# Two attention and MLP layers plus a looped 16-head attention layer

A Trainium2 kernel in raw Bass, and a series of changes to it. Each change is traced through the code, then its result is given.

The kernel runs two attention-plus-MLP layers and then a 16-head attention layer in four trips of a hardware loop, each trip handling four heads. The weight stream lands in `raw`, and the scalar and vector engines split each unit into a high part `wh` and a low part `wl`, which the tensor engine multiplies as three products, mostly into the PSUM banks `acc`. `evac` copies row tile 0 of a group on the scalar engine and row tile 1 on the vector engine, counted by `ev_act` and `ev_dve`. Attention maps pass from scores in `pair` through mask and maximum (vector), exponential (scalar), transposes in `ptp` and products in `acc[2]` and `acc[3]`. Every hand-over between engines is an explicit semaphore wait.

## The inputs

The reference program's inputs, by name, type and shape:

~~~text
x: float32 [1, 256, 1024]
attn_norm: float32 [2, 1024]
mlp_norm: float32 [2, 1024]
mlp_w1: float32 [2, 1024, 4096]
mlp_w2: float32 [2, 4096, 1024]
ab_w_in: float32 [1, 1024, 2912]
ab_b_forget: float32 [1, 8]
a_kv_norm: float32 [1, 256]
a_w_uk: float32 [1, 256, 8, 48]
a_w_uv: float32 [1, 256, 8, 64]
a_kidx_norm: float32 [1, 64]
ab_w_out: float32 [1, 1024, 1024]
c_w_in: float32 [1, 1024, 1840]
c_b_gate: float32 [1, 48]
c_pe_k: float32 [1, 32, 64]
c_pe_v: float32 [1, 32, 64]
c_cmp_k_w1: float32 [1, 2048, 128]
c_cmp_k_w2: float32 [1, 128, 64]
c_cmp_v_w1: float32 [1, 2048, 128]
c_cmp_v_w2: float32 [1, 128, 64]
c_w_out: float32 [1, 1024, 1024]
final_norm: float32 [1024]
l0_norm_g_2: float32 [1024]
l0_w_in_2: float32 [1024, 8192]
l0_q_norm_g_2: float32 [64]
l0_k_norm_g_2: float32 [64]
l0_lam_q1_2: float32 [64]
l0_lam_k1_2: float32 [64]
l0_lam_q2_2: float32 [64]
l0_lam_k2_2: float32 [64]
l0_head_norm_g_2: float32 [128]
l0_w_out_2: float32 [2048, 1024]
l1_norm_g_2: float32 [1024]
l1_w_in_2: float32 [1024, 4096]
l1_lam_re_2: float32 [128, 64]
l1_lam_im_2: float32 [128, 64]
l1_log_dt_2: float32 [128]
l1_b_re_2: float32 [128, 64, 16]
l1_b_im_2: float32 [128, 64, 16]
l1_c_re_2: float32 [128, 16, 64]
l1_c_im_2: float32 [128, 16, 64]
l1_d_2: float32 [2048]
l1_w_glu_2: float32 [2048, 2048]
l1_b_glu_2: float32 [2048]
l1_w_out_2: float32 [2048, 1024]
~~~

## The kernel

This version passes the check below. Parts that the changes do not touch are left out, as marked.

~~~python
from contextlib import ExitStack
import numpy as np
import concourse.bass as bass
from concourse import mybir
F32 = mybir.dt.float32
F32R = mybir.dt.float32r
ALU = mybir.AluOpType
ACT = mybir.ActivationFunctionType
AX = mybir.AxisListType
P = 128
SEQ = 256
T = SEQ // P
D = 1024
KD = D // P
DFF = 4096
HD = 64
ROPE = 16
HALF = ROPE // 2
SCALE = HD ** -0.5
EPS = 1e-6
NEG = -1e30
PICKED = -3e38
A_HEADS = B_HEADS = IDX_HEADS = 8
KV_RANK = 256
NOPE = HD - ROPE
AB_W = (512, 256, 16, 512, 64, 8, 512, 512, 512, 8)
(AQ, ACKV, AKR, AQI, AKI, AWI, BQ, BK, BV, BF, AB_IN) = np.cumsum((0,) + AB_W).tolist()
N_KEEP = 64
C_HEADS = 16
CG = 2
HPG = C_HEADS // CG
C_W = (1024, 128, 128, 128, 128, 128, 128, 48)
(CQ, CKC, CVC, CKS, CVS, CKW, CVW, CGL, C_IN) = np.cumsum((0,) + C_W).tolist()
CMP_LEN, CMP_STRIDE = 32, 16
N_CMP = (SEQ - CMP_LEN) // CMP_STRIDE + 1
NJ = CMP_LEN // 2
L_HEADS = 16
L_SCALE = SCALE * HD
BRANCH = 2048
VDIM = 128
LAM_0 = 0.8 - 0.6
STEPS = 4
HPS = L_HEADS // STEPS
UW = 1024
RAW = 5
SPLIT = 4
LEAD = 3
GW = 512
U_AB = 0
U_KV = U_AB + 4 * 6
U_ABO = U_KV + 2
U_M0 = U_ABO + 8
FT = DFF // P
U_C = U_M0 + 2 * FT
U_CMP = U_C + 4 * 4
U_CO = U_CMP + 4
U_M1 = U_CO + 8
U_L = U_M1 + 2 * FT
UPS = 20
UNITS = U_L + UPS * STEPS
TPP, PASSES = 10, 3
assert UPS % RAW == UPS % SPLIT == 0 and 2 * TPP == UPS and TPP * PASSES == FT - 2
G_AB, G_KV, G_ABO, G_C, G_CO, G_L = 0, 6, 8, 10, 14, 16
def left(g):
    return g - min(max(g - G_ABO, 0), 2) - min(max(g - G_CO, 0), 2)
H_AB, H_M0, H_C, H_M1, H_F = 4, 8, 12, 16, 18
H_END = H_F + 4 * STEPS
KEYS = P + SEQ
C_ID = 0
C_TRI = C_ID + P
C_CAUS = C_TRI + P
C_DIST = C_CAUS + KEYS
C_COS = C_DIST + KEYS
C_SIN = C_COS + T * HALF
C_CB = C_SIN + T * HALF
C_CM = C_CB + T * N_CMP
C_BM = C_CM + T * N_CMP
C_SEL = C_BM + HPG
C_SLOPE = C_SEL + B_HEADS * P
C_ALL = C_SLOPE + L_HEADS
G_ATTN0, G_MLP0, G_ATTN1, G_MLP1, G_L0, G_KVN = 0, 8, 16, 24, 32, 40
PE_K, PE_V, W2K, W2V = 42, 58, 74, 138
GQ, GK = 202, 203
COL_ALL = 204
R_W = (8, 64, 48, 64, 64, 64, 64, 128, 1024)
# ... lines 86 to 110 left out
class Chain:
    def __init__(self, eng, sem):
        self.eng, self.sem, self.n = eng, sem, 0
    def link(self, *instructions):
        for ins in instructions:
            ins.then_inc(self.sem, 1)
            self.n += 1
        self.eng.wait_ge(self.sem, self.n)
def at(n, i=None, per=0):
    return n if i is None else i * per + n
def program(nc, x, stream, consts_d, cols_d, rows_d, out, stop=6):
    LIMIT = {1: U_M0, 2: U_C, 3: U_M1, 4: U_L, 5: U_L, 6: UNITS}[stop] + LEAD
    H_AT = {1: H_AB, 2: H_M0, 3: H_C, 4: H_M1, 5: H_F, 6: H_END}[stop]
    with ExitStack() as ctx:
        def sb(name, shape, dt=F32):
            return ctx.enter_context(nc.sbuf_tensor(name, shape, dt))
        def sem(name):
            return ctx.enter_context(nc.semaphore(name))
# ... lines 129 to 134 left out
        Y = sb("Y", [P, T, AB_IN])
        QK = sb("QK", [P, 21, SEQ])
# ... lines 137 to 164 left out
        acc = [ctx.enter_context(nc.psum_tensor(f"acc{i}", [P, 512], F32)) for i in range(4)]
        pair = [ctx.enter_context(nc.psum_tensor(f"pair{i}", [P, 512], F32)) for i in range(2)]
        ptp = ctx.enter_context(nc.psum_tensor("ptp", [P, 512], F32))
        misc = ctx.enter_context(nc.psum_tensor("misc", [P, 512], F32))
# ... lines 169 to 199 left out
        TK = ((0, 0, P), (1, P, SEQ))
        def rope_tab(c, heads):
            v = cst[:, c:c + T * HALF].rearrange("p (t d) -> p t d", t=T)
            return v.unsqueeze(2).broadcast_to([P, T, heads, HALF])
        def heads_of(ap, n):
            return ap.rearrange("p t (h d) -> p t h d", h=n)
        def ss(n):
            return st[:, 2 * n:2 * n + 2]
        def rr(n):
            return st[:, 64 + 2 * n:64 + 2 * n + 2]
        N_A0, N_M0, N_A1, N_M1, N_F, N_L = range(6)
        S_CKV, S_KI = 6, 7
        r2 = st[:, 128:130]
        def mm3(out_, ah, al, bh, bl, start, stop_):
            nc.tensor.matmul(out_, ah, bh, start=start, stop=False, skip_group_check=True)
            nc.tensor.matmul(out_, ah, bl, start=False, stop=False, skip_group_check=True)
            return nc.tensor.matmul(out_, al, bh, start=False, stop=stop_, skip_group_check=True)
        def pe_group(pe, g, u0, n, w, k0=0, block_b=None, i=None, free=None):
            for uu in range(n):
                u = u0 + uu
                pe.wait_ge(w_lo, at(u + 1, i, UPS))
                if uu == 0 and free is not None:
                    free()
                elif uu == 0 and g >= 2:
                    pe.wait_ge(ev_act, left(g - 1))
                    pe.wait_ge(ev_dve, left(g - 1))
                if block_b is not None:
                    pe.wait_ge(lo_out, 4 * block_b + uu + 1)
                for kk in range(2):
                    k = k0 + 2 * uu + kk
                    for t in range(T):
                        ts = slice(t * P, (t + 1) * P)
                        ws = slice(kk * GW, kk * GW + w)
                        last = mm3(acc[2 * (g % 2) + t][:, 0:w], xh[:, k, ts], xl[:, k, ts],
                                   wh[:, u % SPLIT, ws], wl[:, u % SPLIT, ws],
                                   uu == 0 and kk == 0, uu == n - 1 and kk == 1)
                last.then_inc(w_used, 1)
        def pe_turn_block(pe, b, src):
            for cc in range(4):
                q = 4 * b + cc
                if q >= 2:
                    pe.wait_ge(lo_out, q - 1)
                for c in range(2):
                    for t in range(T):
                        f = (2 * cc + c) * P
                        last = nc.tensor.transpose(pair[q % 2][:, c * SEQ + t * P:c * SEQ + (t + 1) * P],
                                                   src[:, t, f:f + P], ident)
                last.then_inc(turned, 1)
        def pe_turn_z(pe, z, blocks):
            for c, tiles in enumerate(blocks):
                for t in range(T):
                    last = nc.tensor.transpose(pair[z % 2][:, c * SEQ + t * P:c * SEQ + (t + 1) * P],
                                               tiles[t], ident)
            last.then_inc(z_turned, 1)
        def pe_scores(m, qi, ki, half, keys=None, moff=0):
            b = slice(64 * half, 64 * half + 64)
            for t, k0, nk in TK:
                last = nc.tensor.matmul(pair[m % 2][:, k0:k0 + nk], QK[b, qi, t * P:(t + 1) * P],
                                        QK[b, ki, 0:nk], start=True, stop=keys is None,
                                        skip_group_check=True)
                if keys is not None:
                    last = nc.tensor.matmul(pair[m % 2][:, k0:k0 + nk], keys[0], keys[1][:, 0:nk],
                                            start=False, stop=True, skip_group_check=True)
            last.then_inc(scored, 1)
        def pe_turn_p(src):
            for t, k0, nk in TK:
                for s in range(nk // P):
                    a = k0 + s * P
                    last = nc.tensor.transpose(ptp[:, a:a + P], src[:, a:a + P], ident)
            return last
        def pe_pv(dst, src, v, w):
            for t, k0, nk in TK:
                for s in range(nk // P):
                    a = k0 + s * P
                    last = nc.tensor.matmul(dst[:, t * w:(t + 1) * w], src[:, a:a + P], v(s),
                                            start=s == 0, stop=s == nk // P - 1, skip_group_check=True)
            return last
        def act_split(act, u, i=None):
            if u >= LIMIT:
                return
            act.wait_ge(landed[u % RAW], at(16 * (u // RAW + 1), i, 16 * UPS // RAW))
            if u >= SPLIT:
                act.wait_ge(w_used, at(u - SPLIT + 1, i, UPS))
            nc.scalar.activation(wh[:, u % SPLIT, :], raw[:, u % RAW, :], ACT.Copy).then_inc(w_hi, 1)
        def dve_split(dve, u, i=None):
            if u >= LIMIT:
                return
            dve.wait_ge(w_hi, at(u + 1, i, UPS))
            nc.vector.tensor_tensor(wl[:, u % SPLIT, :], raw[:, u % RAW, :],
                                    wh[:, u % SPLIT, :].bitcast(F32), ALU.subtract).then_inc(w_lo, 1)
# ... lines 290 to 318 left out
        def act_sumsq(act, n):
            for t in range(T):
                last = nc.scalar.activation(o_tok[:, t, :], h[:, t, :], ACT.Square,
                                            accum_out=ss(n)[:, t:t + 1])
            last.then_inc(sq_done, 1)
        def pool_rsqrt(dst, src, width, chain_link):
            chain_link(nc.gpsimd.tensor_scalar(dst, src, 1.0 / width, EPS, ALU.mult, ALU.add))
            return nc.gpsimd.tensor_tensor(dst, dst, mhalf[:, 0:dst.shape[1]], ALU.pow)
        def evac(eng, g, u_end, t, dst, scale, w, i=None, view=None):
            eng.wait_ge(w_used, at(u_end, i, UPS))
            src = acc[2 * (g % 2) + t][:, 0:w]
            if view is not None:
                src = view(src)
            if t == 0:
                nc.scalar.activation(dst, src, ACT.Copy, scale=scale[:, 0:1]).then_inc(ev_act, 1)
            else:
                nc.vector.tensor_scalar(dst, src, scale[:, 1:2], None, ALU.mult).then_inc(ev_dve, 1)
        def rope(eng, chain, ap, heads, tmp, done=None):
            x1, x2 = ap[:, :, :, 0:HALF], ap[:, :, :, HALF:ROPE]
            c, s = rope_tab(C_COS, heads), rope_tab(C_SIN, heads)
# ... lines 339 to 350 left out
        def tiles_of(src, c0):
            return [src[:, t, c0:c0 + P] for t in range(T)]
        B_QB, B_KB, B_QI, B_KI, B_QA, B_KA = 0, 4, 8, 12, 13, 17
# ... lines 354 to 360 left out
        Z_AB = 0
        NZ_AB = (len(ab_blocks) + 1) // 2
        kcd = ka[:, :, 0:4, :]
        vcd = ka[:, :, 4:8, :]
        B_KC, B_VC, B_Q, B_KS, B_KW = 0, 2, 4, 12, 13
# ... lines 366 to 369 left out
        Z_C = NZ_AB
        NZ_C = (len(c_blocks) + 1) // 2
        Z_L = Z_C + NZ_C
        def z_out(z, n, dst, scale=None):
            d, s = dst.rearrange("p c s -> p (c s)"), pair[z % 2][:, 0:n * SEQ]
            if z % 2 == 0:
                ins = nc.scalar.activation(d, s, ACT.Copy, scale=1.0 if scale is None else scale)
            elif scale is None:
                ins = nc.vector.tensor_copy(d, s)
            else:
                ins = nc.vector.tensor_scalar(d, s, scale, None, ALU.mult)
            ins.then_inc((z_act, z_dve)[z % 2], 1)
        def z_free(eng, z):
            if z >= 2:
                eng.wait_ge((z_act, z_dve)[z % 2], z // 2)
        cum = sml[:, 0:16].rearrange("p (t h) -> p t h", t=T)
        fl = sml[:, 16:32].rearrange("p (t h) -> p t h", t=T)
# ... lines 387 to 405 left out
        def o_ss(hd):
            return sml[:, 272 + 2 * hd:274 + 2 * hd]
        def o_rs(hd):
            return sml[:, 280 + 2 * hd:282 + 2 * hd]
        def tab(hd):
            return va[:, hd % 2, 0:KEYS]
        def wt(hd):
            return (work, abias)[hd % 2]
        block = ctx.enter_context(nc.Block())
        def phase(n):
            return n <= stop
        def map_of(m):
            if m < 8:
                return (B_QB + m // 2, B_KB + m // 2, m % 2,
                        lambda s: Y[:, s, BV + HD * m:BV + HD * (m + 1)])
            if m < 16:
                i = m - 8
                return B_QA + i // 2, B_KA + i // 2, i % 2, lambda s: va[:, s, HD * i:HD * (i + 1)]
            i, br, g = (m - 16) // 4, (m - 16) // 2 % 2, m % 2
            v0 = (CVS, CVW)[br] + HD * g
            return B_Q + i, (B_KS, B_KW)[br], g, lambda s: Y[:, s, v0:v0 + HD]
        AB_MAPS, C_MAPS = range(0, 16), range(16, 48)
# ... lines 428 to 431 left out
            def load(r, u):
                nc.sync.dma_start(raw[:, r, :], stream[u]).then_inc(landed[r], 16)
# ... lines 434 to 442 left out
            sp.wait_ge(h_done, H_AT)
            for t in range(T):
                nc.sync.dma_start(out[t], h[:, t, :]).then_inc(stored, 16)
            sp.wait_ge(stored, 16 * T)
        @block.tensor
        def _(pe):
            mm = nc.tensor.matmul
            def blocks(z0, blks, js, ready):
                for j in js:
                    ready(j)
                    z_free(pe, z0 + j)
                    pe_turn_z(pe, z0 + j, blks[2 * j:2 * j + 2])
            def maps(ms, extra=None):
                n0, n1 = ms[0], ms[-1] + 1
                for m in range(n0, n1 + 2):
                    if m < n1:
                        qi, ki, half, _ = map_of(m)
                        if m >= 2:
                            pe.wait_ge(masked, m - 1)
                        pe_scores(m, qi, ki, half, extra(m) if extra else None)
                    if n0 < m <= n1:
                        pe.wait_ge(exped, m)
                        pe.wait_ge(p_out, m - 1)
                        pe_turn_p(pr[:, (m - 1) % 2, :]).then_inc(p_turned, 1)
                    if m >= n0 + 2:
                        j = m - 2
                        pe.wait_ge(p_out, j + 1)
                        if j >= 2:
                            pe.wait_ge(o_out, j - 1)
                        pe_pv(acc[2 + j % 2], pt[:, j % 2, :], map_of(j)[3],
                              HD).then_inc(pv_done, 1)
            def mlp(f0, u0, b):
                for k in range(4):
# ... lines 476 to 509 left out
            for g in range(6):
                pe_group(pe, G_AB + g, U_AB + 4 * g, 4, min(GW, AB_IN - g * GW),
                         block_b=0 if g == 0 else None)
            pe.wait_ge(ev_act, left(G_KV))
            pe.wait_ge(ev_dve, left(G_KV))
            for c in range(2):
                for t in range(T):
# ... lines 517 to 528 left out
            mm(misc[0:8, 384:512], lsg[:, 1, :], tri, start=False, stop=True,
               skip_group_check=True).then_inc(pe_prep, 1)
            pe.wait_ge(c_lo, 1)
            pe_group(pe, G_KV, U_KV, 1, A_HEADS * NOPE, k0=KD)
            pe_group(pe, G_KV + 1, U_KV + 1, 1, 512, k0=KD)
            def ab_ready(j):
                if j == 4:
                    pe.wait_ge(roped, 2)
                if j == 6:
                    pe.wait_ge(dve_prep, 3)
                    pe.wait_ge(q_roped, 2)
                if j == 8:
                    pe.wait_ge(ev_act, left(G_KV + 2))
                    pe.wait_ge(ev_dve, left(G_KV + 2))
                    pe.wait_ge(roped, 4)
            blocks(Z_AB, ab_blocks, range(4, NZ_AB), ab_ready)
# ... lines 545 to 556 left out
            def forget(m):
                s = C_SEL + m * P
                return (cst[0:B_HEADS, s:s + P], cumt) if m < 8 else None
# ... lines 560 to 568 left out
            if stop >= 3:
# ... lines 570 to 615 left out
                        last = nc.tensor.transpose(pair[0][0:HPG * N_CMP, (t * CG + g) * P:(t * CG + g + 1) * P],
                                                   pc[:, c0:c0 + HPG * N_CMP], ident)
                last.then_inc(pe_prep, 1)
                pe.wait_ge(dve_prep, 10)
                pe.wait_ge(ev_act, left(G_CO))
                pe.wait_ge(ev_dve, left(G_CO))
                for t in range(T):
                    for g in range(CG):
                        k = t * CG + g
                        last = mm(acc[k][:, :], pct[:, k * P:(k + 1) * P], vcb[:, g * 512:(g + 1) * 512],
                                  start=True, stop=True, skip_group_check=True)
                last.then_inc(pe_prep, 1)
                maps(C_MAPS)
                pe.wait_ge(o_out, 48)
                pe_turn_block(pe, 4, o_tok)
                for g in range(2):
                    pe_group(pe, G_CO + g, U_CO + 4 * g, 4, GW, block_b=4 if g == 0 else None)
            if stop >= 4:
                pe.wait_ge(h_done, H_C)
                pe_turn_block(pe, 5, h)
                mlp(FT, U_M1, 5)
            if stop >= 6:
                pe.wait_ge(h_done, H_F)
                pe_turn_block(pe, 6, h)
                E0 = left(G_L)
                with pe.Fori(0, STEPS) as i:
                    for j in range(4):
                        def free(j=j):
                            if j < 2:
                                pe.wait_ge(h_done, i * 4 + (H_F - 4 + 2 * (j + 1)))
                            else:
                                pe.wait_ge(ev_act, i * 4 + (E0 + j - 1))
                                pe.wait_ge(ev_dve, i * 4 + (E0 + j - 1))
                        pe_group(pe, G_L + j, U_L + 4 * j, 4, GW, i=i, free=free,
                                 block_b=6 if j == 0 else None)
                    pe.wait_ge(l_m1, i + 1)
                    for j in range(4):
                        if j < 2:
                            pe.wait_ge(l_ol, i * 2 + (2))
                        else:
                            pe.wait_ge((z_act, z_dve)[j % 2], i * 2 + (Z_L + j) // 2)
                        src = (j // 2) * GW + (j % 2) * 2 * P
                        pe_turn_z(pe, Z_L + j, [tiles_of(Y, src), tiles_of(Y, src + P)])
                    pe.wait_ge(z_act, i * 2 + (Z_L // 2 + 2))
                    pe.wait_ge(z_dve, i * 2 + (Z_L // 2 + 2))
                    for s in range(HPS + 2):
                        if s < HPS:
                            for a in range(2):
                                m = 48 + 2 * s + a
                                pe.wait_ge(masked, i * 8 + (m - 1))
                                pe_scores(m, s, 4 + s, a)
                        if 1 <= s <= HPS:
                            hd = s - 1
                            pe.wait_ge(l_w, i * HPS + (HPS + hd + 1))
                            pe.wait_ge(l_wo, i * HPS + (HPS + hd))
                            pe_turn_p(wt(hd)).then_inc(l_wt, 1)
                        if s >= 2:
                            hd = s - 2
                            pe.wait_ge(l_wo, i * HPS + (HPS + hd + 1))
                            if hd >= 2:
                                pe.wait_ge(l_o, i * HPS + (HPS + hd - 1))
                            elif hd == 0:
                                pe.wait_ge(ev_act, i * 4 + (E0 + 4))
                                pe.wait_ge(ev_dve, i * 4 + (E0 + 4))
                            v0 = 2 * GW + VDIM * hd
                            pe_pv(acc[2 + hd % 2], pt[:, hd % 2, :],
                                  lambda c: Y[:, c, v0:v0 + VDIM], VDIM).then_inc(l_pv, 1)
                    pe.wait_ge(l_o, i * HPS + (HPS + HPS))
                    for cc in range(2):
# ... lines 685 to 692 left out
                    for j in range(2):
                        def free(j=j):
                            pe.wait_ge(ev_act, i * 4 + (E0 + j + 3))
                            pe.wait_ge(ev_dve, i * 4 + (E0 + j + 3))
                        pe_group(pe, G_L + j, U_L + 16 + 2 * j, 2, GW, k0=KD, i=i, free=free)
        @block.scalar
        def _(act):
            s_ = nc.scalar
            for d, src in ((cst, consts_d), (col, cols_d), (row, rows_d)):
                s_.dma_start(d[:, :], src).then_inc(c_in, 16)
            def split(u, i=None):
                act_split(act, u, i)
            def group(g, u0, n, dst, scale, w, view=None, i=None):
                for uu in range(n):
                    split(u0 + uu + LEAD, i)
                evac(act, g, u0 + n, 0, dst, scale, w, i, view)
            def maps(ms):
                for m in ms:
                    act.wait_ge(negated, m + 1)
                    if m >= 2:
                        act.wait_ge(p_turned, m - 1)
                    for t, k0, nk in TK:
                        last = s_.activation(pr[:, m % 2, k0:k0 + nk], sm[:, m % 2, k0:k0 + nk], ACT.Exp,
                                             bias=nb[:, m, t:t + 1], scale=SCALE,
                                             accum_out=su[:, m, t:t + 1])
                    last.then_inc(exped, 1)
            def mlp(f0, u0):
                def relu(f, u_end, i=None):
                    act.wait_ge(w_used, at(u_end, i, UPS))
                    if f0 + f >= 2:
                        act.wait_ge(sqr_done, at(f0 + f - 1, i, TPP))
                    s_.activation(hr[:, f % 2, :], (ptp, misc)[f % 2][:, 0:SEQ], ACT.Relu).then_inc(relu_done, 1)
                def high(f, u_free, i=None):
                    act.wait_ge(sqr_done, at(f0 + f + 1, i, TPP))
                    act.wait_ge(w_used, at(u_free, i, UPS))
                    s_.activation(hh[:, f % 2, :], hq[:, f % 2, :], ACT.Copy).then_inc(hid_hi, 1)
                split(u0 + LEAD)
                split(u0 + 1 + LEAD)
# ... lines 731 to 750 left out
            for g in range(6):
# ... lines 752 to 757 left out
                else:
                    group(g, 4 * g, 4, Y[:, 0, g * GW:g * GW + w], rr(N_A0), w)
            act.wait_ge(ev_act, left(G_KV))
            act.wait_ge(ev_dve, left(G_KV))
            for t in range(T):
                s_.activation(hr[:, t, 0:KV_RANK], Y[:, t, ACKV:ACKV + KV_RANK], ACT.Square,
# ... lines 764 to 773 left out
            act.wait_ge(dve_prep, 1)
            s_.activation(fe, fe, ACT.Exp, scale=-1.0).then_inc(act_c, 1)
            act.wait_ge(act_c, 1)
            s_.activation(fe, fe, ACT.Ln, bias=1.0).then_inc(act_prep, 1)
            for z in (0, 2):
                act.wait_ge(z_turned, z + 1)
# ... lines 780 to 788 left out
            for y in range(IDX_HEADS):
                act.wait_ge(idx_scored, y + 1)
                if y >= 2:
                    act.wait_ge(idx_sum, y - 1)
                s_.activation(sm[:, y % 2, :], pair[y % 2][:, 0:KEYS], ACT.Relu).then_inc(idx_relu, 1)
            maps(AB_MAPS)
            act_turn_block(act, 1)
# ... lines 796 to 801 left out
            if stop >= 3:
# ... lines 803 to 813 left out
                act.wait_ge(dve_prep, 5)
                s_.activation(gate, gate, ACT.Tanh, scale=0.5).then_inc(act_prep, 1)
                for z in range(Z_C + Z_C % 2, Z_L, 2):
                    j = 2 * (z - Z_C)
                    act.wait_ge(z_turned, z + 1)
                    z_out(z, 2, QK[:, j:j + 2, :])
                act.wait_ge(dve_c2, 1)
                s_.activation(xw_h[:, :], xw[:, :], ACT.Copy).then_inc(act_prep, 1)
                for uu in range(4):
                    split(U_CMP + uu + LEAD)
                act.wait_ge(dve_c2, 2)
                s_.activation(gy, gy, ACT.Tanh, scale=0.7978845608028654).then_inc(act_prep, 1)
                act.wait_ge(dve_c2, 3)
                s_.activation(pc[:, :], pc[:, :], ACT.Exp, scale=SCALE).then_inc(act_prep, 1)
                act.wait_ge(pe_prep, 5)
                for g in range(CG):
                    last = s_.activation(o_tok[:, 0, g * 512:(g + 1) * 512], acc[g][:, :], ACT.Copy)
                last.then_inc(act_prep, 1)
                maps(C_MAPS)
                act_turn_block(act, 4)
# ... lines 834 to 842 left out
            if stop >= 6:
                act.wait_ge(l_qv, 1)
                s_.activation(sml[:, 300:302], sml[:, 300:302], ACT.Exp).then_inc(l_qv, 1)
                act_turn_block(act, 6, G_L0)
                act_sumsq(act, N_L)
                act.wait_ge(rstd_done, 6)
                with act.Fori(0, STEPS) as i:
                    for j in range(4):
                        if j == 0:
                            act.wait_ge(l_o, i * HPS + (HPS))
                        group(G_L + j, U_L + 4 * j, 4, Y[:, 0, j * GW:(j + 1) * GW], rr(N_L), GW, i=i)
                    act.wait_ge(ev_dve, i * 4 + left(G_L) + 4)
                    act.wait_ge(ev_act, i * 4 + left(G_L) + 4)
                    act.wait_ge(l_ss, i + 1)
                    act.wait_ge(l_ol, i * 2 + (2))
                    s_.activation(o_tok[:, :, 512:1024], Y[:, :, 3 * GW:4 * GW], ACT.Tanh,
                                  scale=0.5).then_inc(l_tz, 1)
                    for j in (0, 2):
                        act.wait_ge(z_turned, i * 4 + (Z_L + j + 1))
                        z_out(j, 2, QK[:, 2 * j:2 * j + 2, :], col[:, (GQ, GK)[j // 2]:(GQ, GK)[j // 2] + 1])
                    for s in range(HPS + 3):
                        if s >= 3:
                            hd = s - 3
                            act.wait_ge(l_pv, i * HPS + (hd + 1))
                            for t in range(T):
                                o0 = t * VDIM
                                last = s_.activation(hr[:, hd % 2, o0:o0 + VDIM], acc[2 + hd % 2][:, o0:o0 + VDIM], ACT.Square,
                                                     accum_out=o_ss(hd)[:, t:t + 1])
                            last.then_inc(l_os, 1)
                        if s < HPS:
                            for a in range(2):
                                m = 48 + 2 * s + a
                                act.wait_ge(negated, i * 8 + (m + 1))
                                act.wait_ge(l_w, i * HPS + (HPS + s))
                                for t, k0, nk in TK:
                                    last = s_.activation(pr[:, a, k0:k0 + nk], sm[:, a, k0:k0 + nk], ACT.Exp,
                                                         bias=nb[:, m, t:t + 1], scale=L_SCALE,
                                                         accum_out=su[:, m, t:t + 1])
                                last.then_inc(exped, 1)
                    for cc in range(2):
                        act.wait_ge(l_ot, i * 2 + (cc + 1))
                        s_.activation(xh[:, KD + 2 * cc:KD + 2 * cc + 2, :].rearrange("p c s -> p (c s)"),
                                      pair[cc][:, :], ACT.Copy).then_inc(l_oh, 1)
                    for uu in range(4):
                        split(U_L + 16 + uu + LEAD, i)
        @block.gpsimd
        def _(pool):
            g = nc.gpsimd
            pc_ = Chain(pool, pool_c)
# ... lines 892 to 894 left out
            g.memset(eps[:, 1:2], EPS * VDIM)
            g.memset(zero[:].bitcast(F32), 0.0).then_inc(pool_const, 1)
            pool.wait_ge(pool_const, 1)
            def residual_rstd(n, count):
                pool.wait_ge(sq_done, count)
                pool_rsqrt(rr(n), ss(n), D, pc_.link).then_inc(rstd_done, 1)
            def mlp_rstd(n, count):
                pool.wait_ge(sq_done, count)
                pc_.link(pool_rsqrt(rr(n), ss(n), D, pc_.link))
                g.tensor_tensor(r2, rr(n), rr(n), ALU.mult).then_inc(rstd_done, 1)
            def mlp(f0):
                def square(f, i=None):
                    pool.wait_ge(relu_done, at(f0 + f + 1, i, TPP))
                    if f0 + f >= 2:
                        pool.wait_ge(hid_lo, at(f0 + f - 1, i, TPP))
                    g.tensor_tensor(hq[:, f % 2, :], hr[:, f % 2, :], hr[:, f % 2, :],
                                    ALU.mult).then_inc(sqr_done, 1)
                square(0)
                square(1)
                with pool.Fori(0, PASSES) as i:
                    for f in range(TPP):
                        square(f + 2, i)
            residual_rstd(N_A0, 1)
            pool.wait_ge(c_in, 48)
            pool.wait_ge(ev_act, left(G_KV))
            pool.wait_ge(ev_dve, left(G_KV))
            tmp = hq[:, :, :].rearrange("p a s -> p (a s)")
            rope(g, pc_, heads_of(Y[:, :, AQI:AQI + 512], 8), 8, tmp, roped)
            pool.wait_ge(roped, 2)
            rope(g, pc_, Y[:, :, AKR:AKR + HD].unsqueeze(2), 1, tmp)
            for t in range(T):
                g.tensor_copy(ka[:, t, :, 0:ROPE], Y[:, t, AKR:AKR + ROPE].unsqueeze(1)
                              .broadcast_to([P, 8, ROPE])).then_inc(roped, 1)
            pool.wait_ge(a_stat, 1)
            pc_.link(pool_rsqrt(rr(S_CKV), ss(S_CKV), KV_RANK, pc_.link))
# ... lines 930 to 933 left out
            if stop >= 3:
                residual_rstd(N_A1, 3)
                pool.wait_ge(ev_act, left(G_CO))
                pool.wait_ge(ev_dve, left(G_CO))
                tmp = hq[:, 0, :]
                for c0 in (CKC, CKS, CKW):
                    rope(g, pc_, heads_of(Y[:, :, c0:c0 + P], 2), 2, tmp)
                for t in range(T):
                    for c0, dst in ((CKC, kcd), (CVC, vcd)):
                        s = Y[:, t, c0:c0 + P].rearrange("p (g d) -> p g d", g=CG)
                        g.tensor_copy(dst[:, t].rearrange("p (g a) d -> p g a d", g=CG),
                                      s.unsqueeze(2).broadcast_to([P, CG, 2, HD])).then_inc(roped, 1)
            if stop >= 4:
                mlp_rstd(N_M1, 4)
# ... lines 948 to 950 left out
            if stop >= 6:
                residual_rstd(N_L, 6)
                with pool.Fori(0, STEPS) as i:
                    qk = Y[:, :, 0:2 * GW]
                    pool.wait_ge(ev_act, i * 4 + (left(G_L) + 2))
                    pool.wait_ge(ev_dve, i * 4 + (left(G_L) + 2))
                    pool.wait_ge(l_ol, i * 2 + (2))
                    g.tensor_tensor(o_tok[:, :, :], qk, qk, ALU.mult).then_inc(l_sq, 1)
                    pool.wait_ge(l_ss, i + 1)
                    g.tensor_tensor(qrs, qss, eps[:, 0:1].broadcast_to([P, 32]), ALU.add).then_inc(l_rs, 1)
                    pool.wait_ge(l_rs, i * 2 + 1)
                    g.tensor_tensor(qrs, qrs, mhalf[:, 0:32], ALU.pow).then_inc(l_rs, 1)
                    pool.wait_ge(l_rs, i * 2 + 2)
                    for t in range(T):
# ... lines 965 to 971 left out
                    def table(hd):
                        g.tensor_tensor(tab(hd), dist, sl4[:, hd:hd + 1].broadcast_to([P, KEYS]),
                                        ALU.mult).then_inc(l_tab, 1)
                    table(0)
                    for s in range(HPS + 3):
                        if s >= 3:
                            hd = s - 3
                            pool.wait_ge(l_os, i * HPS + (hd + 1))
                            g.tensor_tensor(o_rs(hd), o_ss(hd), eps[:, 1:2].broadcast_to([P, 2]),
                                            ALU.add).then_inc(l_ov, 1)
                            pool.wait_ge(l_ov, i * HPS + (hd + 1))
                            g.tensor_tensor(o_rs(hd), o_rs(hd), mhalf[:, 0:2], ALU.pow).then_inc(l_or, 1)
                        if 1 <= s <= HPS:
                            hd = s - 1
                            pool.wait_ge(l_rc, i * HPS + (hd + 1))
                            pool.wait_ge(exped, i * 8 + (48 + 2 * hd + 1))
                            for t, k0, nk in TK:
                                last = g.tensor_tensor(pr[:, 0, k0:k0 + nk], pr[:, 0, k0:k0 + nk],
                                                       rs[:, 48 + 2 * hd, t:t + 1].broadcast_to([P, nk]),
                                                       ALU.mult)
                            last.then_inc(l_p0, 1)
                        if s < HPS - 1:
                            if s >= 1:
                                pool.wait_ge(masked, i * 8 + (48 + 2 * s))
                            table(s + 1)
        @block.vector
        def _(dve):
            v_ = nc.vector
            ch = Chain(dve, dve_c)
            def split(u, i=None):
                dve_split(dve, u, i)
            def group(g, u0, n, dst, scale, w, view=None, i=None):
                for uu in range(n):
                    split(u0 + uu + LEAD, i)
                evac(dve, g, u0 + n, 1, dst, scale, w, i, view)
            def residual_group(g, u0, n, half, i=None):
                for uu in range(n):
                    split(u0 + uu + LEAD, i)
                dve.wait_ge(w_used, at(u0 + n, i, UPS))
                for t in range(T):
                    hs = h[:, t, half * 512:(half + 1) * 512]
                    v_.tensor_tensor(hs, acc[2 * (g % 2) + t][:, :], hs, ALU.add).then_inc(h_done, 1)
            def mask_max(m, bias, cq=None, i=None):
                dve.wait_ge(scored, at(m + 1, i, 8))
                if m >= 2:
                    dve.wait_ge(exped, at(m - 1, i, 8))
                if i is not None:
                    v_.memset(held[:, :], 0.0)
                for t, k0, nk in TK:
                    last = v_.tensor_tensor_reduce(sm[:, m % 2, k0:k0 + nk], pair[m % 2][:, k0:k0 + nk],
                                                   bias[:, k0:k0 + nk], 1.0, -3.4e38, ALU.add, ALU.max,
                                                   mx[:, m, t:t + 1])
                last.then_inc(masked, 1)
                dve.wait_ge(masked, at(m + 1, i, 8))
                if cq is None:
                    v_.tensor_scalar(nb[:, m, :], mx[:, m, :], -(SCALE if i is None else L_SCALE), None, ALU.mult).then_inc(negated, 1)
                else:
                    ch.link(v_.scalar_tensor_tensor(out=fm[:, m, :], in0=mx[:, m, :], scalar=SCALE, in1=cq,
                                                    op0=ALU.mult, op1=ALU.add))
                    v_.tensor_tensor(nb[:, m, :], cq, fm[:, m, :], ALU.subtract).then_inc(negated, 1)
            def p_evac(m):
                dve.wait_ge(p_turned, m + 1)
                if m >= 2:
                    dve.wait_ge(pv_done, m - 1)
                v_.tensor_copy(pt[:, m % 2, :], ptp[:, 0:KEYS]).then_inc(p_out, 1)
            def o_evac(m):
                dve.wait_ge(pv_done, m + 1)
                ch.link(v_.reciprocal(rs[:, m, :], su[:, m, :]))
# ... lines 1040 to 1055 left out
                last.then_inc(o_out, 1)
            def maps(ms, bias, cq=None, between=None):
                n0, n1 = ms[0], ms[-1] + 1
                for m in range(n0, n1 + 2):
                    if m < n1:
                        mask_max(m, bias(m), cq(m) if cq else None)
                    if between:
                        between(m)
                    if n0 < m <= n1:
                        p_evac(m - 1)
                    if m >= n0 + 2:
                        o_evac(m - 2)
            def mlp(f0, u0):
                def low(f, i=None):
                    dve.wait_ge(hid_hi, at(f0 + f + 1, i, TPP))
                    v_.tensor_tensor(hl[:, f % 2, :], hq[:, f % 2, :], hh[:, f % 2, :].bitcast(F32),
                                     ALU.subtract).then_inc(hid_lo, 1)
# ... lines 1073 to 1084 left out
                dve.wait_ge(w_used, u + 2)
                dve.wait_ge(rstd_done, 2 if f0 == 0 else 4)
                for t in range(T):
                    for half in range(2):
                        hs = h[:, t, half * 512:(half + 1) * 512]
                        v_.scalar_tensor_tensor(out=hs, in0=acc[2 * t + half][:, :], scalar=r2[:, t:t + 1],
                                                in1=hs, op0=ALU.mult, op1=ALU.add).then_inc(h_done, 1)
            for u in range(LEAD):
                split(u)
            dve.wait_ge(c_in, 48)
            dve_turn_block(dve, 0, G_ATTN0)
            for g in range(6):
# ... lines 1097 to 1101 left out
                evac(dve, g, 4 * g + 4, 1, Y[:, 1, g * GW:g * GW + w], rr(N_A0), w)
            dve.wait_ge(ev_act, left(G_KV))
            dve.wait_ge(ev_dve, left(G_KV))
            ch.link(v_.tensor_tensor(fl, Y[:, :, BF:BF + 8],
                                     row[:, R_BF:R_BF + 8].unsqueeze(1).broadcast_to([P, T, 8]), ALU.add))
# ... lines 1107 to 1115 left out
            last.then_inc(c_lo, 1)
            dve.wait_ge(act_prep, 1)
            v_.scalar_tensor_tensor(out=lsg, in0=fl, scalar=0.0, in1=fe, op0=ALU.min,
                                    op1=ALU.subtract).then_inc(dve_prep, 1)
# ... lines 1120 to 1132 left out
            ch.link(v_.tensor_copy(cum, misc[:, 0:16].rearrange("p (t h) -> p t h", t=T)))
            v_.tensor_scalar(cumt[:, :], misc[0:8, 256:512], -1.0 / SCALE, None, ALU.mult).then_inc(dve_prep, 1)
            group(G_KV, U_KV, 1, ka[:, 1, :, ROPE:HD], rr(S_CKV), A_HEADS * NOPE,
                  view=lambda v: v.rearrange("p (h e) -> p h e", h=A_HEADS))
# ... lines 1137 to 1152 left out
            def top8():
                ch.link(*[v_.max(m8[:, t, :], work[:, k0:k0 + nk]) for t, k0, nk in TK])
                ch.link(*[v_.match_replace(work[:, k0:k0 + nk], m8[:, t, :], work[:, k0:k0 + nk], PICKED)
                          for t, k0, nk in TK])
            def between(m):
                if m < N_KEEP // 8:
                    top8()
                if m == N_KEEP // 8 - 1:
                    ch.link(v_.tensor_scalar(abias[:, :], work[:, :], PICKED / 2, NEG, ALU.is_gt, ALU.mult))
                    ch.link(v_.tensor_tensor(abias[:, :], abias[:, :], caus, ALU.add))
# ... lines 1163 to 1170 left out
            if stop >= 3:
                dve_turn_block(dve, 3, G_ATTN1)
                for g in range(4):
# ... lines 1174 to 1178 left out
                    evac(dve, G_C + g, U_C + 4 * g + 4, 1, Y[:, 1, g * GW:g * GW + w], rr(N_A1), w)
                dve.wait_ge(ev_act, left(G_CO))
                dve.wait_ge(ev_dve, left(G_CO))
                rope(v_, ch, heads_of(Y[:, :, CQ:CQ + 1024], 16), 16, o_tok[:, 0, :], q_roped)
                g3 = gate.rearrange("p (t c) -> p t c", t=T)
                v_.tensor_tensor(g3, Y[:, :, CGL:CGL + 48],
                                 row[:, R_BG:R_BG + 48].unsqueeze(1).broadcast_to([P, T, 48]),
                                 ALU.add).then_inc(dve_prep, 1)
                for z in range(Z_C + 1 - Z_C % 2, Z_L, 2):
                    j = 2 * (z - Z_C)
                    dve.wait_ge(z_turned, z + 1)
                    z_out(z, 2, QK[:, j:j + 2, :])
                dve.wait_ge(act_prep, 2)
                ch.link(v_.tensor_scalar(gate, gate, 0.5, 0.5, ALU.mult, ALU.add))
                dve.wait_ge(z_act, (Z_L + 1) // 2)
# ... lines 1194 to 1235 left out
                NH = C_HEADS
# ... lines 1237 to 1358 left out
    def columns(w, c0, c1):
        g = np.zeros((w.shape[0], GW), np.float32)
        g[:, :c1 - c0] = w[:, c0:c1]
        return g.reshape(-1, 2, P, GW).transpose(0, 2, 1, 3).reshape(-1, P, UW)
    def projection(w):
        n = w.shape[1]
        return [columns(w, c, min(c + GW, n)) for c in range(0, n, GW)]
    def mlp(w1, w2):
        up = w1.reshape(KD, P, FT, P).transpose(2, 1, 0, 3).reshape(FT, 1, P, UW)
        down = w2.reshape(FT, 1, P, UW)
        out = [up[0], up[1]]
        for f in range(FT - 2):
            out += [up[f + 2], down[f]]
        return out + [down[FT - 2], down[FT - 1]]
    def compress(w):
        return [w.reshape(2, NJ // 2, P, P).transpose(0, 2, 1, 3).reshape(2, P, UW)]
# ... lines 1375 to 1383 left out
def kernel(**inputs):
# ... lines 1385 to 1391 left out
    def chunks(v):
        return v.reshape(-1, P).T
    cols = [chunks(a["attn_norm"][0]), chunks(a["mlp_norm"][0]), chunks(a["attn_norm"][1]),
# ... lines 1395 to 1397 left out
            np.tile(a["l0_q_norm_g_2"], 2)[:, None], np.tile(a["l0_k_norm_g_2"], 2)[:, None]]
# ... lines 1399 to 1406 left out
    args = [nc.dram_tensor(n, v.shape, F32, kind="ExternalInput").ap() for n, v in arrays.items()]
    out = nc.dram_tensor("out", (T, P, D), F32, kind="ExternalOutput").ap()
# ... lines 1409 to 1412 left out
~~~

## The check

Each version is built for the chip and then run in the instruction-level simulator with its race detector on. The run must end, and the outputs must be finite and agree with the reference within bounds. A version can fail by a data race (a PSUM bank conflict among them), a semaphore race, a deadlock, NaN or inf, wrong values, a read of memory that it has not written, or a refusal by the build. The simulator fills memory that was never written with NaN and refuses most reads of bytes that still belong to an earlier tile.

## Change 1, to the kernel above

~~~diff
--- before.py
+++ after.py
@@ -452,6 +452,9 @@
                     ready(j)
                     z_free(pe, z0 + j)
                     pe_turn_z(pe, z0 + j, blks[2 * j:2 * j + 2])
+            def keep_clock(n):
+                for _ in range(n):
+                    mm(acc[0][:, :], zero[:, 0:P], zero[:, :], start=True, stop=True, skip_group_check=True)
             def maps(ms, extra=None):
                 n0, n1 = ms[0], ms[-1] + 1
                 for m in range(n0, n1 + 2):
@@ -625,6 +628,7 @@
                         last = mm(acc[k][:, :], pct[:, k * P:(k + 1) * P], vcb[:, g * 512:(g + 1) * 512],
                                   start=True, stop=True, skip_group_check=True)
                 last.then_inc(pe_prep, 1)
+                pe.wait_ge(act_prep, 6)
                 maps(C_MAPS)
                 pe.wait_ge(o_out, 48)
                 pe_turn_block(pe, 4, o_tok)
@@ -648,6 +652,8 @@
                                 pe.wait_ge(ev_dve, i * 4 + (E0 + j - 1))
                         pe_group(pe, G_L + j, U_L + 4 * j, 4, GW, i=i, free=free,
                                  block_b=6 if j == 0 else None)
+                    pe.wait_ge(ev_act, i * 4 + (E0 + 4))
+                    pe.wait_ge(ev_dve, i * 4 + (E0 + 4))
                     pe.wait_ge(l_m1, i + 1)
                     for j in range(4):
                         if j < 2:
@@ -664,6 +670,7 @@
                                 m = 48 + 2 * s + a
                                 pe.wait_ge(masked, i * 8 + (m - 1))
                                 pe_scores(m, s, 4 + s, a)
+                        keep_clock(8)
                         if 1 <= s <= HPS:
                             hd = s - 1
                             pe.wait_ge(l_w, i * HPS + (HPS + hd + 1))
~~~

The change defines `keep_clock`, which issues zero matmuls into `acc[0]`, calls `keep_clock(8)` in each step of the tensor engine's last loop, and adds waits on `act_prep`, `ev_act` and `ev_dve`. Two things are to be checked: whether every `evac` read of `acc[0]` is finished before `keep_clock(8)` overwrites it, and whether `act_prep` reaches 6 without needing anything that follows the wait.

`left(G_L)` makes `E0` 12, and each trip adds four to `ev_act`. Groups `j` = 0 and 2 fill `acc[0]` and `acc[1]`; `evac` reads `acc[0]` on the scalar engine (`t == 0`) and `acc[1]` on the vector engine. `pe.wait_ge(ev_act, i * 4 + (E0 + 4))` asks for all four copies of trip `i`, and `free` already awaited the previous residual read through `h_done`. The next owner of `acc[0]` is the `U_L + 16` group, whose first matmul has start set. The Trainium skill's PSUM page has matmuls complete in program order, so the zeros are replaced before `w_used` admits a reader.

The scalar engine raises `act_prep` at the `ACT.Ln`, the gate's `ACT.Tanh`, the `xw_h` copy, the `gy` tanh, the `pc` exponential and the copies of `acc[0]` and `acc[1]`: six. The products into `acc` use `pct`, made from the exponentiated `pc`, so five have passed. The sixth waits on `act.wait_ge(pe_prep, 5)`, and the tensor engine's `last.then_inc(pe_prep, 1)` stands directly before the new wait. No circle closes.

Verdict: it passes the check.

Result: the version passed the check.

## Change 2, on top of change 1

~~~diff
--- before.py
+++ after.py
@@ -463,6 +463,7 @@
                         if m >= 2:
                             pe.wait_ge(masked, m - 1)
                         pe_scores(m, qi, ki, half, extra(m) if extra else None)
+                    keep_clock(2)
                     if n0 < m <= n1:
                         pe.wait_ge(exped, m)
                         pe.wait_ge(p_out, m - 1)
@@ -652,8 +653,6 @@
                                 pe.wait_ge(ev_dve, i * 4 + (E0 + j - 1))
                         pe_group(pe, G_L + j, U_L + 4 * j, 4, GW, i=i, free=free,
                                  block_b=6 if j == 0 else None)
-                    pe.wait_ge(ev_act, i * 4 + (E0 + 4))
-                    pe.wait_ge(ev_dve, i * 4 + (E0 + 4))
                     pe.wait_ge(l_m1, i + 1)
                     for j in range(4):
                         if j < 2:
~~~

The change calls `keep_clock(2)` in every round of the tensor engine's `maps` and removes the `ev_act` and `ev_dve` waits before the `l_m1` wait. Two things are to be checked: whether the waits left in the loop order the scalar engine's `evac` reads of `acc[0]` before `keep_clock(8)`, and whether `acc[0]` has no pending reader when `maps(AB_MAPS)` and `maps(C_MAPS)` start.

`keep_clock(8)` stands behind `pe.wait_ge(z_act, i * 2 + (Z_L // 2 + 2))`. `Z_L` is even, since `z_out(j, ...)` reads the `pair` tile that `pe_turn_z(pe, Z_L + j, ...)` filled, so `z_act` enters the loop at `Z_L // 2` and the threshold needs both scalar `z_out` calls of trip `i`. In the scalar queue they follow `act.wait_ge(ev_dve, i * 4 + left(G_L) + 4)` and the same wait on `ev_act`: 4i + 16, all four groups on both engines. The `acc[0]` reads of groups 0 and 2 are therefore complete, and `free` awaited the earlier residual read through `h_done`.

Before `maps(AB_MAPS)`, `ab_ready` waits for `left(G_KV + 2)` = 8 copies, and the last group in `acc[0]` is `G_KV` = 6. Before `maps(C_MAPS)`, `left(G_CO)` = 12 covers the C groups, and `pe.wait_ge(act_prep, 6)` covers the scalar copies of `acc[0]` and `acc[1]`, the sixth increment. Inside the rounds `pe_pv` writes only `acc[2 + j % 2]`, so `acc[0]` has no reader there.

Verdict: it passes the check.

Result: the version passed the check.

## Change 3, on top of change 1

~~~diff
--- before.py
+++ after.py
@@ -463,6 +463,7 @@
                         if m >= 2:
                             pe.wait_ge(masked, m - 1)
                         pe_scores(m, qi, ki, half, extra(m) if extra else None)
+                    keep_clock(2)
                     if n0 < m <= n1:
                         pe.wait_ge(exped, m)
                         pe.wait_ge(p_out, m - 1)
@@ -628,7 +629,6 @@
                         last = mm(acc[k][:, :], pct[:, k * P:(k + 1) * P], vcb[:, g * 512:(g + 1) * 512],
                                   start=True, stop=True, skip_group_check=True)
                 last.then_inc(pe_prep, 1)
-                pe.wait_ge(act_prep, 6)
                 maps(C_MAPS)
                 pe.wait_ge(o_out, 48)
                 pe_turn_block(pe, 4, o_tok)
~~~

The change calls `keep_clock(2)` in every round of the tensor engine's `maps` and removes the wait for `act_prep` 6 before `maps(C_MAPS)`. Two things are to be checked: whether all earlier reads of `acc[0]` are finished when `maps(AB_MAPS)` starts, and whether the scalar engine's copy of `acc[0]` into `o_tok` is ordered before the first `keep_clock(2)` of `maps(C_MAPS)`.

Groups 0 to 7 precede `maps(AB_MAPS)`, and the even ones use `acc[0]`, read by the scalar `evac`. `ab_ready` waits for `ev_act` at `left(G_KV + 2)` = 8, one count for each group, so those reads are finished and the first place holds.

Before `maps(C_MAPS)` the tensor engine writes products into `acc[0]` to `acc[3]` and raises `pe_prep`. The scalar engine, behind `act.wait_ge(pe_prep, 5)`, then copies `acc[g]` into `o_tok`. The tensor engine goes straight on: round `m` = 16 waits for `masked` 15, which the sixteen AB maps already gave, issues its scores and then `keep_clock(2)`, which writes all of `acc[0]`. Round 17 waits for `masked` 16, also past, and writes it twice more. Its first wait on scalar work, `pe.wait_ge(exped, m)`, comes only after that.

Four matmuls thus write the bank with nothing ordering them against the scalar copy. The Trainium skill's PSUM page makes this a real collision on the chip too, and the copy can pick up zeros in place of the products.

Verdict: it fails with a data race.

Result: the version failed with a data race.

~~~text
PsumBankConflict: PSUM bank conflict (core 0): Activation READ(acc0) and the earlier PE WRITE(acc0) both use PSUM bank 0, partitions 0-31, and nothing orders them: the earlier instruction is PE instruction #2244 and engine Activation is only synchronized with PE instructions through #2236. Two engines may not access one 2048-byte PSUM bank within the same 32-partition quadrant at the same time, reads included and whether or not their bytes overlap (here partitions 0-127 on PE and 0-127 on Activation): the bank is one single-ported RAM per partition and the hardware does not arbitrate. On trn2 the NEFF runs to completion and NRT reports TRAINIUM_NC_ERROR_TYPE_PSUM_COLLISION (NRT_EXEC_COMPLETED_WITH_ERR, code 1004), a colliding read can return corrupted data and a colliding Activation or DVE write is mostly dropped; measured for every pairing of a PE write, an Activation read or write and a DVE read or write in one block, clean across quadrants and across banks. Order the two with a semaphore wait, or put them on different banks. (neuron-cc's scheduler fences such pairs, in a pass concourse does not run; Tile serializes the accesses to each PSUM bank.)
[cut]
~~~

## Change 4, on top of change 1

~~~diff
--- before.py
+++ after.py
@@ -463,6 +463,7 @@
                         if m >= 2:
                             pe.wait_ge(masked, m - 1)
                         pe_scores(m, qi, ki, half, extra(m) if extra else None)
+                    keep_clock(2)
                     if n0 < m <= n1:
                         pe.wait_ge(exped, m)
                         pe.wait_ge(p_out, m - 1)
~~~

The change calls `keep_clock(2)` after the scores in every round of the tensor engine's `maps`, which serves both `AB_MAPS` and `C_MAPS`. Two things are to be checked: whether every read of `acc[0]` from the earlier groups is finished before `maps(AB_MAPS)` starts, and whether the wait for `act_prep` 6 covers every read of `acc[0]` still pending before `maps(C_MAPS)`.

Eight groups run before `maps(AB_MAPS)`. Groups 0, 2, 4 and 6 use `acc[0]`, and `evac` reads it on the scalar engine with one `ev_act` per group. `map_of` reaches block `B_KA + 3` = 20, so the 21 blocks make eleven pairs and `ab_ready` meets `j == 8`. There the tensor engine waits for `left(G_KV + 2)` = 8, which includes group 6. It also waits for `roped` 4, which Pool raises after `pool_const`, so `zero` is filled.

Groups 10 to 13 bring `ev_act` to 12, which is `left(G_CO)`, awaited before the four products. After these the scalar engine copies `acc[0]` and `acc[1]` into `o_tok`. Its `act_prep` increments run `ACT.Ln`, gate, `xw_h`, `gy`, `pc`, copies, so 6 is the completion of the copies, and `pe.wait_ge(act_prep, 6)` stands before the first round.

Within the rounds `pe_pv` writes `acc[2 + j % 2]`, so `acc[0]` has no reader. The groups that use it afterwards begin with start set on the same engine, whose matmuls complete in program order, and no zero survives.

Verdict: it passes the check.

Result: the version passed the check.

## Change 5, to the kernel above

~~~diff
--- before.py
+++ after.py
@@ -866,7 +866,7 @@
                             act.wait_ge(l_pv, i * HPS + (hd + 1))
                             for t in range(T):
                                 o0 = t * VDIM
-                                last = s_.activation(hr[:, hd % 2, o0:o0 + VDIM], acc[2 + hd % 2][:, o0:o0 + VDIM], ACT.Square,
+                                last = s_.activation(hr[:, 0, 0:VDIM], acc[2 + hd % 2][:, o0:o0 + VDIM], ACT.Square,
                                                      accum_out=o_ss(hd)[:, t:t + 1])
                             last.then_inc(l_os, 1)
                         if s < HPS:
~~~

The change makes every `ACT.Square` activation of the last loop write its elementwise output to `hr[:, 0, 0:VDIM]`, in place of a region chosen by `hd % 2` and `o0`. Two things are to be checked: whether successive writes to that one region are ordered as the race detector requires, and whether nothing reads the squares from `hr`, only the sums in `o_ss(hd)`.

Inside `for t in range(T)` the scalar engine issues two activations for each head. The first stands behind `act.wait_ge(l_pv, i * HPS + (hd + 1))`; the second follows with no wait, and only the second raises `l_os`. With the region chosen by `o0` they wrote columns 0 to 127 and 128 to 255. Now both write `hr[:, 0, 0:VDIM]`, the same 128 columns of every partition. The Trainium skill's ScalarE page says that back-to-back ACTIVATEs overlap, so issue order does not make the first write complete before the second starts. The kernel itself puts `act.wait_ge(act_c, 1)` between its two activations on `fe`. For head 0 the write at `t` = 1 meets the write at `t` = 0 with no semaphore between them, which the race detector refuses.

On the reading side, no printed line after the loop's squares reads `hr`; Pool's `square` belongs to the earlier MLPs, and Pool takes only the sums in `o_ss(hd)`. A chip would not be harmed by the unordered scratch writes. The rule of the check is broken at the first head.

Verdict: it fails with a data race.

Result: the version failed with a data race.

~~~text
RaceCondition: Single-core race (core 0)
WRITE(hr) without proper synchronization with prior op WRITE(hr) which is Activation instruction #560, but this WRITE is only synchronized with Activation instructions through #555.
Prior Instruction I-4789 : ACT Activation wait:S[l_pv]>=R[Activation_tmp_4786] out=[dt.float32@hr_set:[[512, 128], [1, 128]], dt.float32@sml_set+272:[[640, 128], [1, 1]]] in=[dt.float32@acc2_set:[[512, 128], [1, 128]], 0, 1, 0] func=ActivationFunctionType.Square 
Current Instruction I-4790 : ACT Activation out=[dt.float32@hr_set:[[512, 128], [1, 128]], dt.float32@sml_set+273:[[640, 128], [1, 1]]] in=[dt.float32@acc2_set+128:[[512, 128], [1, 128]], 0, 1, 0] func=ActivationFunctionType.Square  update:S[l_os]++1
~~~
